# A change to a kernel

A Trainium2 kernel in Tile. Each change is traced through the code before it is run; then its result is given, and at the end why.

## The inputs

From the reference program:

~~~python
D_MODEL = 1024
BATCH = 1
SEQ = 128
DEPTH = 2
DEC_BATCH = 1
DEC_SEQ = 1024
PAST_LEN = 256
GRID_W = 64
GROUP_W = D_MODEL // 4
HEAD_DIM = 64
MLA_HEADS = GROUP_W // HEAD_DIM
MLA_NOPE = 64
MLA_ROPE = 32
MLA_VDIM = HEAD_DIM
MLA_KV_RANK = 128
MLA_QK = MLA_NOPE + MLA_ROPE
SWA_HEADS = GROUP_W // HEAD_DIM
SWA_KV_HEADS = 2
SWA_HD = HEAD_DIM
SWA_WINDOW = 128
SWA_BLOCK = 128
GDN_HEADS = GROUP_W // HEAD_DIM
GDN_DK = HEAD_DIM
GDN_DV = HEAD_DIM
GDN_CONV = 3
GDN_CHUNK = 64
HY_WIDTH = GROUP_W
HY_ORDER = 2
HY_CONV = 3
HY_BANDS = 8
HY_EMB = 1 + 2 * HY_BANDS
HY_FF = 64
D_FF = 4 * D_MODEL
Q_BLOCK = 128
ROPE_BASE = 10000.0
EPS = 1e-6
F32 = jnp.float32
IN_SIZES = (MLA_HEADS * MLA_QK, MLA_KV_RANK, MLA_ROPE,
            SWA_HEADS * SWA_HD, SWA_KV_HEADS * SWA_HD, SWA_KV_HEADS * SWA_HD,
            GDN_HEADS * (2 * GDN_DK + GDN_DV), GDN_HEADS * GDN_DV, 2 * GDN_HEADS, 2 * GDN_HEADS,
            (HY_ORDER + 1) * HY_WIDTH)
IN_COLS = sum(IN_SIZES)
~~~

The reference program's inputs, by name, type and shape:

~~~text
x_prompt: float32 [1, 128, 1024]
x_sample: float32 [1, 1024, 1024]
cache_mla_ckv: float32 [1, 2, 256, 128]
cache_mla_kpe: float32 [1, 2, 256, 32]
cache_swa_k: float32 [1, 2, 256, 2, 64]
cache_swa_v: float32 [1, 2, 256, 2, 64]
state_gdn: float32 [1, 2, 2, 4, 64, 64]
c: float32 [1, 1024]
c_ctx: float32 [1024]
w_ada: float32 [2, 1024, 6144]
b_ada: float32 [2, 6144]
g_pre_mix: float32 [2, 1024]
g_post_mix: float32 [2, 1024]
g_pre_mlp: float32 [2, 1024]
g_post_mlp: float32 [2, 1024]
w_in: float32 [2, 1024, 2864]
w_out: float32 [2, 1024, 1024]
mla_kv_norm: float32 [2, 128]
mla_w_ukv: float32 [2, 128, 512]
swa_sink: float32 [2, 4]
gdn_conv: float32 [2, 3, 768]
gdn_a_log: float32 [2, 2, 4]
gdn_dt_bias: float32 [2, 2, 4]
gdn_norm: float32 [2, 64]
hy_conv: float32 [2, 3, 768]
hy_w1: float32 [2, 17, 64]
hy_b1: float32 [2, 64]
hy_w2: float32 [2, 64, 64]
hy_b2: float32 [2, 64]
hy_w3: float32 [2, 64, 512]
hy_freq: float32 [2, 2, 64]
hy_decay: float32 [2, 512]
hy_bias: float32 [2, 2, 256]
mlp_w1: float32 [2, 1024, 4096]
mlp_w2: float32 [2, 4096, 1024]
~~~

## The kernel

This version passes the check below. Parts that the changes do not touch are left out, as marked.

~~~python
import contextlib
import itertools
import math
import numpy as np
import concourse.bass as bass
import concourse.bacc as bacc
import concourse.tile as tile
from concourse import mybir
from concourse.bass_utils import run_bass_kernel_spmd
F32 = mybir.dt.float32
F32R = mybir.dt.float32r
I32 = mybir.dt.int32
# ... lines 13 to 17 left out
DEPTH = 2
T = 1152
NT = 9
EPS = 1e-6
BIG = 1.0e30
# ... lines 23 to 26 left out
PL = 4
AT = 2
NCH = ((0, 384), (384, 384), (768, 384))
def shape_constants():
    f = np.float32
    c = {}
    c["ident"] = np.eye(128, dtype=f)
    i = np.arange(128)
    same = (i[:, None] // 64) == (i[None, :] // 64)
    c["tri"] = np.concatenate([same & (i[:, None] <= i[None, :]), same & (i[:, None] >= i[None, :]),
# ... lines 37 to 43 stand in the diff
    def angles(dim):
        n = dim // 4
        inv = (f(10000.0) ** (-np.arange(n, dtype=f) / f(n))).astype(f)
        t = np.arange(1024)
        a = np.concatenate([(t // 64).astype(f)[:, None] * inv, (t % 64).astype(f)[:, None] * inv], -1)
        return np.cos(a).astype(f), np.sin(a).astype(f)
    def rope_rows(dim):
        co, si = angles(dim)
        C = np.repeat(co, 2, 1).T
        S = np.repeat(si, 2, 1).T * np.where(np.arange(dim) % 2 == 0, -1.0, 1.0)[:, None]
        r = 128 // dim
        return np.tile(C, (r, 1)), np.tile(S, (r, 1))
    c["rope_a"] = np.stack(rope_rows(32), 0).astype(f)
    c["rope_b"] = np.stack(rope_rows(64), 0).astype(f)
    co, si = angles(32)
    C = np.repeat(co, 2, 1)
    S = np.repeat(si, 2, 1) * np.where(np.arange(32) % 2 == 0, -1.0, 1.0)[None, :]
    c["rope_k"] = np.stack([C, S], 0).reshape(2, 8, 128, 32).transpose(2, 0, 1, 3).astype(f)
    def feats(L):
        t = np.arange(L, dtype=f)
        w = (f(2.0 * math.pi) * t / f(L)).astype(f)
        bands = np.linspace(1e-4, 7, 8, dtype=f)
        a = (w[:, None] * bands).astype(f)
        return np.concatenate([(t / f(L - 1))[:, None], np.cos(a), -np.sin(a)], -1).T.astype(f)
    c["feats"] = np.concatenate([feats(1024), feats(128)], 1)
    dist = lambda L: -np.abs(np.arange(L) - L // 2).astype(f) / f(L / 2)
    c["ndist"] = np.concatenate([dist(1024).reshape(8, 128), dist(128).reshape(1, 128)], 0).T.astype(f)
    n2 = np.arange(128, dtype=np.float64)
# ... lines 72 to 78 left out
        dr, di = np.cos(th.T) * wgt, np.sin(th.T) * wgt
        iv += [dr, -di] + ([] if k1 in (0, 6) else [di, dr])
    c["fwd"] = np.stack(fw, 1).astype(f)
    c["inv"] = np.stack(iv, 1).astype(f)
    th = 2 * math.pi * np.outer(np.arange(128), np.arange(97)) / 192
    c["fwdp"] = np.stack([np.cos(th), -np.sin(th)], 1).astype(f)
    th = 2 * math.pi * np.outer(np.arange(97), np.arange(64, 192)) / 192
    wgt = np.where((np.arange(97) == 0) | (np.arange(97) == 96), 1.0, 2.0)[:, None] / 192
    c["invp"] = np.concatenate([np.stack([np.cos(th) * wgt, -np.sin(th) * wgt], 1), np.zeros((31, 2, 128))], 0).astype(f)
    return {k: np.ascontiguousarray(v) for k, v in c.items()}
def cols_in(w_in):
    o = {}
    p = 0
    for n, s in (("mq", 384), ("ckv", 128), ("kpe", 32), ("sq", 256), ("sk", 128), ("sv", 128),
                 ("gqkv", 768), ("gz", 256), ("ga", 8), ("gb", 8), ("hu", 768)):
        o[n] = np.arange(p, p + s)
# ... lines 95 to 101 left out
    B = np.concatenate([o["ga"], o["gb"], o["kpe"]])
    wa = w_in[:, :, np.concatenate(A)].reshape(DEPTH, 8, 128, 22, 128).transpose(0, 3, 2, 1, 4)
    wb = w_in[:, :, B].reshape(DEPTH, 8, 128, 48).transpose(0, 2, 1, 3)
    return wa, wb
def layouts(inp):
    a = {k: np.asarray(v) for k, v in inp.items()}
    o = {}
    o["x"] = np.concatenate([a["x_sample"][0], a["x_prompt"][0]], 0)
    o["cond"] = np.stack([a["c"][0], a["c_ctx"]], 0).reshape(2, 8, 128).transpose(2, 1, 0)
# ... lines 111 to 131 left out
    o["g_norm"] = np.concatenate([a["gdn_norm"]] * 2, 1)[:, :, None]
# ... lines 133 to 136 left out
    o["hy_pp"] = np.stack([a["hy_b1"], a["hy_freq"][:, 0], a["hy_b2"], a["hy_freq"][:, 1]], -1)
# ... lines 138 to 140 left out
def bc(ap, n):
    return ap.unsqueeze(len(ap.shape)).broadcast_to(list(ap.shape) + [n])
class Trunk:
    def __init__(self, tc, I, O, dbg=None, stop=None):
        self.tc, self.nc, self.I, self.O = tc, tc.nc, I, O
# ... lines 146 to 150 left out
    def nm(self, s):
        self.n += 1
        return f"{s}_{self.n}"
    def W(self, shape=(T,), dt=F32, name="w", tag=None):
        tag = tag or self.small
        return self.pw[tag].tile([128] + list(shape), dt, tag=tag, name=self.nm(name))
    def H(self, shape=(512,), dt=F32, name="h", tag="H"):
        return self.pw[tag].tile([128] + list(shape), dt, tag=tag, name=self.nm(name))
    def P(self, shape=(512,), name="ps", tag="P"):
        if tag == "Q":
            self.turn = 1 - self.turn
            tag = "QO"[self.turn]
            tag = "q" if tag == "Q" else "O"
        elif tag == "S":
            tag = "q"
        return self.pp[tag].tile([128] + list(shape), F32, tag=tag, name=self.nm(name))
    def S(self, shape, name, bufs=2, dt=F32, p=128):
        return self.psm.tile([p] + list(shape), dt, tag=name, name=self.nm(name), bufs=bufs)
    def C(self, shape, name, src=None):
        t = self.pc.tile([128] + list(shape), F32, tag=name, name=name)
        if src is not None:
            self.nc.sync.dma_start(out=t, in_=src)
        return t
    def dram(self, shape, name):
        return self.pd.tile(list(shape), F32, tag=name, name=name)
# ... lines 176 to 178 left out
    def mm(self, out, l, r, start=True, stop=True):
        self.last = self.nc.tensor.matmul(out, l, r, start=start, stop=stop, skip_group_check=True)
# ... lines 181 to 192 left out
    def lo_of(self, lo, x, hi):
        self.nc.vector.tensor_tensor(out=lo, in0=x, in1=hi.bitcast(F32), op=ALU.subtract)
        return lo
    def load_rows(self, src, name, tag):
        hi = self.W((1024,), F32R, name + "h", tag[0])
        lo = self.W((1024,), F32R, name + "l", tag[1])
        for q in (slice(0, 512), slice(512, 1024)):
            st = self.H(name=name, tag="T")
            self.nc.sync.dma_start(out=st, in_=src[:, q])
            self.nc.scalar.copy(out=hi[:, q], in_=st)
            self.lo_of(lo[:, q], st, hi[:, q])
        return hi, lo
    def load_cols(self, src, name):
        parts = []
        for q in range(2):
# ... lines 208 to 210 left out
            self.nc.scalar.copy(out=hi, in_=st)
            parts.append((hi, self.lo_of(self.H((4, 128), F32R, name + "l", "L"), st, hi)))
        return lambda k: [x[:, k % 4] for x in parts[k // 4]]
    def bcs(self, ap, shape):
        while len(ap.shape) < len(shape):
            ap = ap.unsqueeze(1)
        return ap.broadcast_to(list(shape))
    def rsqrt_small(self, out, ss, scale, eps=EPS, gs=False):
        V = self.nc.vector
        n = math.prod(ss.shape[1:])
        if n <= 2:
            V.tensor_scalar(out=out, in0=ss, scalar1=scale, scalar2=eps, op0=ALU.mult, op1=ALU.add)
# ... lines 223 to 225 left out
        V.tensor_scalar(out=y, in0=ss, scalar1=scale, scalar2=eps, op0=ALU.mult, op1=ALU.add)
        V.tensor_scalar(out=g.bitcast(I32), in0=y.bitcast(I32), scalar1=-0.5, scalar2=1597463007.0, op0=ALU.mult, op1=ALU.add)
# ... lines 228 to 238 left out
    def exp_small(self, out, x, gs=False):
        V = self.nc.vector
        t, k, a, r = (self.like(x, c, gs) for c in "tkar")
        M, hi = 1.5 * 2 ** 23, 0.693359375
        V.tensor_scalar(out=t, in0=x, scalar1=-87.0, scalar2=88.0, op0=ALU.max, op1=ALU.min)
        V.tensor_scalar(out=k, in0=t, scalar1=1.0 / math.log(2.0), scalar2=M, op0=ALU.mult, op1=ALU.add)
        V.tensor_scalar(out=k, in0=k, scalar1=M, scalar2=None, op0=ALU.subtract)
        V.scalar_tensor_tensor(out=r, in0=k, scalar=-hi, in1=t, op0=ALU.mult, op1=ALU.add)
        V.scalar_tensor_tensor(out=r, in0=k, scalar=hi - math.log(2.0), in1=r, op0=ALU.mult, op1=ALU.add)
        V.tensor_scalar(out=k.bitcast(I32), in0=k, scalar1=127.0, scalar2=8388608.0, op0=ALU.add, op1=ALU.mult)
        V.tensor_scalar(out=a, in0=r, scalar1=1.0 / 5040, scalar2=None, op0=ALU.mult)
        for n in (720.0, 120.0, 24.0, 6.0, 2.0, 1.0):
            V.scalar_tensor_tensor(out=a, in0=a, scalar=1.0 / n, in1=r, op0=ALU.add, op1=ALU.mult)
        V.scalar_tensor_tensor(out=out, in0=a, scalar=1.0, in1=k, op0=ALU.add, op1=ALU.mult)
    def build(self):
        tc, nc = self.tc, self.nc
        with tc.tile_pool(name="dram", bufs=1, space=bass.MemoryType.DRAM) as self.pd, \
# ... lines 256 to 259 left out
            self.pw = {n: pool(n, k) for n, k in (("A", 12), ("B", 12), ("C", 5), ("D", 4), ("T", 4), ("L", 8), ("H", 6))}
# ... lines 261 to 266 left out
    def consts(self):
        I, nc = self.I, self.nc
        cond = self.C((8, 2), "condraw", I["cond"])
        self.cst = self.C((8, 32), "cst")
        nc.vector.memset(self.cst, 0.0)
        nc.scalar.activation(out=self.cst[:, :, 0:2], in_=cond, func=AF.Silu)
        self.ident = self.C((128,), "ident", I["ident"])
        self.mhalf = self.C((1,), "mhalf")
        nc.vector.memset(self.mhalf, -0.5)
        self.mod = [self.C((3, 8, 2, 2), f"mod{l}") for l in range(DEPTH)]
        self.AB = [self.C((2, 8, 2), f"ab{l}") for l in range(DEPTH)]
        self.gvec = {}
        self.bada = [self.C((48,), "bada0", I["b_ada"][0])]
        self.gvec["g_pre_mix", 0] = self.C((8,), "g_pre_mix0", I["g_pre_mix"][0])
    def scratch(self):
        self.fscr = self.dram((128, T), "fscr")
        self.hscr = self.dram((DEPTH, 2, 7, 128, 512), "hscr")
        self.hpscr = self.dram((DEPTH, 97, 2, 512), "hpscr")
# ... lines 285 to 291 stand in the diff
        self.kscr = self.dram((DEPTH, 2, 2, 128, 1408), "kscr")
        self.krscr = self.dram((DEPTH, 2, 32, 1408), "krscr")
        self.vascr = self.dram((DEPTH, 4, 11, 128, 128), "vascr")
        self.qscr = self.dram((DEPTH, 2, 2, 128, T), "qscr")
        self.qrscr = self.dram((DEPTH, 2, 128, T), "qrscr")
        self.skscr = self.dram((DEPTH, 2, 128, 1408), "skscr")
        self.svscr = self.dram((DEPTH, 2, 11, 128, 128), "svscr")
        self.sqscr = self.dram((DEPTH, 2, 2, 128, T), "sqscr")
        self.mscr = self.dram((DEPTH, 8, 2048), "mscr")
# ... lines 301 to 307 stand in the diff
        self.grow = self.dram((DEPTH, 2, 2, 8, 128), "grow")
    def late_consts(self):
        I, nc = self.I, self.nc
        for n in ("g_pre_mix", "g_post_mix", "g_pre_mlp", "g_post_mlp"):
            for l in range(DEPTH):
                if (n, l) not in self.gvec:
                    self.gvec[n, l] = self.C((8,), f"{n}{l}", I[n][l])
        self.bada.append(self.C((48,), "bada1", I["b_ada"][1]))
        self.krow = self.dram((1, 1408), "krowd")
# ... lines 317 to 319 left out
        nc.scalar.copy(out=kr[0:32], in_=st[0:32])
        nc.sync.dma_start(out=self.krow.rearrange("o (p c) -> (o p) c", p=32), in_=kr[0:32, 0:44].bitcast(F32))
    def ada(self, l, g, tag="T"):
        nc = self.nc
        ps = self.P(name="ada")
        for kt in range(8):
            for h in range(4):
                w = self.H(name="wada", tag=tag[h % len(tag)])
                i = nc.sync.dma_start(out=w, in_=self.I["w_ada"][l, kt, :, g * 2048 + h * 512:g * 2048 + (h + 1) * 512])
                self.mm(ps[32 * h:32 * h + 32, :], self.cst[:, kt], w, kt == 0, kt == 7)
# ... lines 330 to 332 left out
        row = self.H(name="adarow")
        nc.scalar.copy(out=row, in_=ps)
# ... lines 335 to 337 left out
        for half in range(2):
            o = self.mod[l][:, g, half * 4:half * 4 + 4]
            b = self.bada[l].rearrange("p (g s h b) -> p g s h b", g=3, s=2, h=2)[:, g, :, half].rearrange("p s b -> p b s")
            nc.vector.tensor_tensor(out=o, in0=pt[:, :, :, half, 0:2], in1=bc(b, 2), op=ALU.add)
# ... lines 342 to 350 left out
    def gate_rows(self, l, which):
# ... lines 352 to 358 left out
        nc.scalar.copy(out=r[:16], in_=pt[:16])
        nc.sync.dma_start(out=self.grow[l, which].rearrange("c k d -> (c k) d"), in_=r[:16])
    def gate_tile(self, l, which, cond, tag):
        src = self.grow[l, which, cond].rearrange("k d -> (k d)").unsqueeze(0).broadcast_to([128, 1024])
        t = [self.H(name="gate", tag=tag) if tag in "TLH" else None for _ in range(2)]
# ... lines 364 to 379 left out
    def rows(self, x):
        r = self.rstd_of(x, "pre")
        self.nc.scalar.activation(out=x[0], in_=x[0], func=AF.Copy, scale=r)
        self.nc.vector.tensor_scalar(out=x[1], in0=x[1], scalar1=r, scalar2=None, op0=ALU.mult)
        return x
    def norm_transpose(self, tags, A, B, psum="Q"):
# ... lines 386 to 388 left out
        def group(g, xs):
            o = 384 * g
            sl = slice(o, o + 384)
            for k in range(8):
# ... lines 393 to 396 left out
                for c, a, b in ((0, 0, 384 if g < 2 else 256), (1, 256, 384)):
                    if c == 0 or g == 2:
                        nc.scalar.activation(out=h[:, a:b], in_=pt[:, a:b], func=AF.Identity,
                                             bias=B[:, k, c:c + 1], scale=A[:, k, c:c + 1])
                nc.vector.tensor_copy(out=hi[k][:, sl], in_=h[:, :384])
                E = nc.gpsimd if k % PL == PL - 1 else nc.vector
                E.tensor_tensor(out=lo[k][:, sl], in0=h[:, :384], in1=hi[k][:, sl].bitcast(F32), op=ALU.subtract)
# ... lines 404 to 412 left out
    def proj_tile(self, l, j, hi, lo, sink, w=None):
        w = w or self.load_cols(self.I["wa"][l, j], "wa")
        for a, n in NCH:
# ... lines 416 to 418 left out
            sink(ps[:, :n], slice(a, a + n))
# ... lines 420 to 432 left out
        self.nc.scalar.copy(out=hi, in_=ps)
        self.nc.vector.tensor_tensor(out=lo, in0=ps, in1=hi.bitcast(F32), op=ALU.subtract)
    def rope_rows(self, x, tab, c):
        nc = self.nc
        C, S, sh = (self.H(name=n) for n in ("rC", "rS", "rsh"))
# ... lines 438 to 443 left out
    def mla_keys(self, l, gab, ckv):
        nc, I = self.nc, self.I
        V = nc.vector
# ... lines 447 to 461 left out
        cc = w[:, 864:1120].rearrange("p (t c) -> p t c", t=2)
        V.tensor_copy(out=kp[:, 10], in_=gab[:, 8, 16:48])
# ... lines 464 to 482 left out
        for m0, mn in ((0, 4), (4, 4), (8, 3)):
# ... lines 484 to 514 left out
        nc, I = self.nc, self.I
# ... lines 516 to 522 left out
        for m0, mn in ((0, 4), (4, 4), (8, 1)):
# ... lines 524 to 544 left out
    def weigh(self, ps, n, scale, V, po, first, last, sub=None, tag=None):
# ... lines 546 to 549 left out
        nc.scalar.copy(out=eh[:, :n], in_=e[:, :n])
        self.lo_of(el[:, :n], e[:, :n], eh[:, :n])
        for v, (dst, cols) in zip(V, sub or [(po[:, :n], slice(0, n))]):
# ... lines 553 to 564 left out
    def finish(self, parts, outs, wait=(3, 5)):
# ... lines 566 to 594 left out
        self.nc.scalar.copy(out=t[a], in_=po[b])
# ... lines 596 to 601 left out
        nc.scalar.copy(out=r[:n], in_=pt[:n])
# ... lines 603 to 607 left out
    def mla_prep(self, l, h):
        nc = self.nc
        tag = self.gdn_tag if h == 2 else self.big
        Q = [self.W(dt=F32R, name="Q", tag=tag) for _ in range(2)]
        K = [self.W(dt=F32R, name="K", tag=tag) for _ in range(2)]
        V = self.W((9, 128), F32R, name="VA", tag=tag)
        E = self.H((128,), F32R, name="vE")
# ... lines 615 to 644 left out
        self.row = nc.sync.dma_start(out=Q[0][96:97, 0:1024].bitcast(F32), in_=self.mscr[l, h:h + 1, 0:1024])
        yield
    def mla_main(self, l, h, job):
        Q, K, V, E = job
        o = self.H(name="o")
        parts = []
        for b in range(2):
            q = [x[:, 512 * b:512 * b + 512] for x in Q]
            po = self.P(name="O", tag="O")
# ... lines 654 to 671 left out
    def mla_prompt(self, l):
        nc = self.nc
        s = slice(1024, T)
        Q, K = (self.W((2, 4, 128), F32R, name=n, tag=self.big) for n in "QK")
        Q, K = ([x[:, i] for i in range(2)] for x in (Q, K))
        V = self.H((4, 128), F32R, name="V")
# ... lines 678 to 698 left out
        po = self.P((4, 128), name="O")
# ... lines 700 to 729 left out
        nc.scalar.copy(out=pm, in_=st)
        return pm
    def swa_prep(self, l, g, sk, pm):
        nc, I = self.nc, self.I
        V = nc.vector
# ... lines 735 to 737 left out
        VA = tile("sVA")
        Q2 = [x[:, 0:1024].rearrange("p (i c) -> p i c", i=2) for x in qt]
        Q, QL = Q2[:2], Q2[2:]
        E = [x[:, 1024:T] for x in qt[:3]]
# ... lines 742 to 763 left out
        for t in range(8):
            m0, m1 = max(t - 1, 0), min(t + 2, 8)
# ... lines 766 to 781 left out
        V.tensor_tensor(out=mx[:, 0], in0=mx[:, 0], in1=mx[:, 1], op=ALU.max)
# ... lines 783 to 788 left out
    def swa_main(self, l, g, job):
        nc, I = self.nc, self.I
        K, K1, Q, QL, VA, E, pm, es = job
        for B2 in range(2):
            parts = []
            o = self.H(name="o")
            for B in (2 * B2, 2 * B2 + 1):
                c0 = (B % 2) * 256
                po = self.P((2, 256), name="sO", tag="O")
# ... lines 798 to 800 left out
                for ki, (m, q0, n) in enumerate(keys):
                    a, b, v = (x[:, m * 128:m * 128 + 128] if m < 9 else E[i] for i, x in ((0, K), (2, K1), (1, VA)))
                    qs = slice(c0 + q0, c0 + q0 + n)
# ... lines 804 to 826 left out
    def swa_prompt(self, l, sk):
        nc, I = self.nc, self.I
        s = slice(1024, T)
        KV = self.W((6, 128), F32R, name="spK", tag=self.big)
        K, V = KV[:, 0:4], KV[:, 4:6]
        Q2 = self.W((2, 4, 128), F32R, name="spQ", tag=self.big)
        Q, QL = Q2[:, 0], Q2[:, 1]
# ... lines 834 to 855 left out
        po = self.P((4, 128), name="sO")
# ... lines 857 to 860 left out
        e = self.weigh(ps.rearrange("p h c -> p (h c)"), 512, 0.125, [V[:, g] for g in range(2)], None, True, True,
                       [(po[:, 2 * g:2 * g + 2], slice(256 * g, 256 * g + 256)) for g in range(2)])
        yield
        o = self.H(name="o")
        self.fold(po.rearrange("p h c -> p (h c)"), o, 0)
        self.finish([(o, e, es)], [(self.oscr[l, 2:4, :, s].rearrange("k (a r) c -> r (k a) c", a=2), o[:64].rearrange("r (h c) -> r h c", h=4))])
        yield
    def attention(self, l, first):
# ... lines 869 to 876 left out
        while "other" not in self.done:
            yield AT
        next(preps[1])
        yield from first
        for i in range(6):
            next(preps[i + 2], None)
            main = self.mla_main(l, i, self.job[i]) if i < 4 else self.swa_main(l, i - 4, self.job[i])
            for _ in weave([(main, 1), (preps[i + 1], PR)] + ([(beside[i], 0.3)] if i in beside else [])):
                yield AT
# ... lines 886 to 888 left out
    def gdn_shared(self, l, gab, tag):
        nc, I = self.nc, self.I
        al = self.S((8,), "al", 1)
        db = self.S((8,), "db", 1)
        with self.tc.issue_after(self.lead.ins):
            nc.sync.dma_start(out=al, in_=I["a_log"][l].broadcast_to([128, 8]))
            nc.sync.dma_start(out=db, in_=I["dt_bias"][l].broadcast_to([128, 8]))
        ea = self.S((8,), "ea", 1)
        self.exp_small(ea, al)
        mid = lambda v: v.unsqueeze(1).broadcast_to([128, 9, 8])
        V = nc.vector
        tmp = self.W((6, 9, 8), name="gsh", tag=tag)
        z, na, u, t, r, w = (tmp[:, i] for i in range(6))
        g = self.S((9, 8), "gg", 1)
        be = self.S((9, 8), "gbe", 1)
        V.tensor_tensor(out=z, in0=gab[:, :, 0:8], in1=mid(db), op=ALU.add)
        V.tensor_scalar(out=na, in0=z, scalar1=-1.0, scalar2=None, op0=ALU.mult)
        V.tensor_tensor(out=na, in0=na, in1=z, op=ALU.min)
        self.exp_small(u, na)
        V.tensor_scalar(out=r, in0=u, scalar1=2.0, scalar2=None, op0=ALU.add)
        V.reciprocal(out=r, in_=r)
        V.tensor_tensor(out=t, in0=u, in1=r, op=ALU.mult)
        V.tensor_tensor(out=w, in0=t, in1=t, op=ALU.mult)
        V.tensor_scalar(out=r, in0=w, scalar1=2.0 / 17.0, scalar2=2.0 / 15.0, op0=ALU.mult, op1=ALU.add)
# ... lines 913 to 915 left out
        V.tensor_tensor(out=r, in0=r, in1=t, op=ALU.mult)
        V.scalar_tensor_tensor(out=z, in0=z, scalar=0.0, in1=r, op0=ALU.max, op1=ALU.add)
        V.scalar_tensor_tensor(out=g, in0=z, scalar=-1.0, in1=mid(ea), op0=ALU.mult, op1=ALU.mult)
        nb = na
        V.tensor_scalar(out=nb, in0=gab[:, :, 8:16], scalar1=-1.0, scalar2=None, op0=ALU.mult)
        self.exp_small(be, nb)
        V.tensor_scalar(out=be, in0=be, scalar1=1.0, scalar2=None, op0=ALU.add)
        V.reciprocal(out=be, in_=be)
        return g.rearrange("p m (d h) -> p m d h", d=2), be.rearrange("p m (d h) -> p m d h", d=2)
    def to_tok(self, src, dst=None, sq=None, tag="Q"):
        nc = self.nc
        for m0, mn in ((0, 4), (4, 4), (8, 1)):
            pt = self.P((4, 128), "tt", tag)
            for j in range(mn):
                self.tr(pt[:, j], src[:, (m0 + j) * 128:(m0 + j + 1) * 128])
            if dst is not None:
                nc.scalar.copy(out=dst[:, m0:m0 + mn], in_=pt[:, :mn])
            if sq is not None:
                nc.scalar.activation(out=sq[:, m0:m0 + mn], in_=pt[:, :mn], func=AF.Square)
    def gdn_prep(self, l, p, g, be, tag):
        nc, I = self.nc, self.I
        V = nc.vector
        W = lambda name, shape=(9, 2, 64): self.W(shape, name=name, tag=tag)
        small = lambda n: self.S((9, 2, 2), n, 2)
        hs = slice(2 * p, 2 * p + 2)
        g = g[:, :, :, hs]
        fl = lambda t: t.rearrange("p m h d -> p m (h d)")
        half = lambda i: slice(64 * i, 64 * i + 64)
        groups = ((0, 4), (4, 4), (8, 1))
        kT, vT, qT = (W(n, (T,)) for n in ("kT", "vT", "qT"))
        for x, j in ((kT, 2 + p), (vT, 4 + p), (qT, p)):
# ... lines 947 to 950 left out
        V.tensor_reduce(out=ssq[:, 0], in_=sq, axis=AX.X, op=ALU.add)
        self.to_tok(qT, None, fl(sq))
        V.tensor_reduce(out=ssq[:, 1], in_=sq, axis=AX.X, op=ALU.add)
        self.to_tok(vT, fl(vtok))
        yield
        rr = self.S((2, 9, 2), "rr", 2)
        self.rsqrt_small(rr, ssq, 1.0, gs=True)
        rk = rr[:, 0]
        rkb = rk.unsqueeze(2).broadcast_to([128, 9, 2, 2])
        beta = small("beta")
        V.tensor_copy(out=beta, in_=be[:, :, :, hs])
        pd = self.P((3, 9, 4), "dec", "Q")
        gc = small("gcp")
        V.tensor_copy(out=gc, in_=g)
        pdv = pd.rearrange("p k m (d h) -> p k m d h", d=2)
        for k in range(2):
            self.mm(pdv[:, 0, :, k], self.tri[:, 128 * k:128 * k + 128], gc[:, :, k])
            self.mm(pdv[:, 1 + k], self.tri[:, 256 + k:257 + k].broadcast_to([128, 128]), gc)
        d = small("dcol")
        V.tensor_copy(out=d, in_=pdv[:, 0])
        rowt = self.S((2, 2, 9, 2), "rows", 1)
        rows = rowt.rearrange("p k d m h -> p k m d h")
        V.tensor_copy(out=rows[:, 0], in_=d)
# ... lines 974 to 979 stand in the diff
        nc.scalar.copy(out=rs[:72], in_=pr[:72])
        rscr = self.dram((2, 2, 9, 2, 128), f"rscr{l}{p}")
        nc.sync.dma_start(out=rscr.rearrange("k d m h t -> (k d m h) t"), in_=rs[:72])
        ekd = small("ekd")
        V.tensor_tensor(out=ekd, in0=eo, in1=rows[:, 1], op=ALU.mult)
        ekt = small("ekt")
        for a in range(2):
            V.tensor_tensor(out=ekt[half(a)], in0=pdv[half(a), 1 + a], in1=d[half(a)], op=ALU.subtract)
        self.exp_small(ekt, ekt, True)
        V.tensor_tensor(out=ekt, in0=ekt, in1=rkb, op=ALU.mult)
        tl = self.S((9, 2, 2), "tl", 2)
        for h in range(2):
            V.tensor_copy(out=tl[half(h)].rearrange("p m a d -> p a m d"), in_=pdv[half(h), 1:3, :, :, h])
        self.exp_small(tl, tl, True)
        yield
        KK, KQ = W("KK"), W("KQ")
        for m0, mn in groups:
            for h in range(2):
                pk = self.P((4, 2, 64), "kk", "Q")
                r = half(h)
                for mi in range(mn):
                    for a in range(2):
                        c = slice((m0 + mi) * 128 + a * 64, (m0 + mi) * 128 + a * 64 + 64)
                        self.mm(pk[half(a), mi, 0], kT[r, c], kT[r, c])
                        self.mm(pk[half(a), mi, 1], kT[r, c], qT[r, c])
                for kind, t in ((0, KK), (1, KQ)):
                    V.tensor_tensor(out=t[:, m0:m0 + mn, h], in0=pk[:, :mn, kind], in1=bc(rk[:, m0:m0 + mn, h], 64), op=ALU.mult)
        yield
        AQ, AT = [], []
# ... lines 1009 to 1015 stand in the diff
                t = W("Q")
                for a in range(2):
                    src = rscr[kind, dr, :, :, half(a)].rearrange("m h t -> (m h) t").unsqueeze(0).broadcast_to([64, 18, 64])
                    nc.sync.dma_start(out=t[half(a)].rearrange("p m h c -> p (m h) c"), in_=src)
                R.append(t)
            V.tensor_tensor(out=R[0], in0=R[0], in1=M1, op=ALU.add)
            nc.scalar.activation(out=R[0], in_=R[0], func=AF.Exp)
            V.tensor_tensor(out=R[1], in0=R[1], in1=KK, op=ALU.mult)
            V.tensor_tensor(out=R[1], in0=R[1], in1=R[0], op=ALU.mult)
            for a in range(2):
                for b in range(2):
                    r0 = a * 64 + b * 32
                    nc.sync.dma_start(out=ascr[dr, a, b].rearrange("q s c -> s q c"),
                                      in_=R[1][r0:r0 + 32, :, :, b * 32:b * 32 + 32].rearrange("p m h c -> p (m h) c"))
            V.tensor_tensor(out=R[0], in0=R[0], in1=KQ, op=ALU.mult)
            AQ.append(R[0])
            AT.append(R[1])
# ... lines 1033 to 1064 stand in the diff
            nc.gpsimd.memset(NT, 0.0)
            for a in range(2):
                for b in range(2):
# ... lines 1068 to 1077 stand in the diff
                pg = self.P((9, 32), "G", "Q")
                for m in range(9):
                    for dr in range(2):
                        ab, bb = dr * 32, 32 - dr * 32
                        for a in range(2):
                            ra = slice(a * 64 + ab, a * 64 + ab + 32)
                            rb = slice(a * 64 + bb, a * 64 + bb + 32)
                            if st == 0:
                                self.mm(pg[rb, m], AT[dr][ra, m, h, bb:bb + 32], NaT[ra, m, h])
                            else:
                                self.mm(pg[ra, m], G[rb, h, m], NTm[dr][rb, m, h, bb:bb + 32])
                if st == 0:
                    V.tensor_copy(out=G[:, h], in_=pg[:, :9])
                else:
                    for dr in range(2):
                        for a in range(2):
                            ra = slice(a * 64 + dr * 32, a * 64 + dr * 32 + 32)
                            bb = 32 - dr * 32
                            nc.scalar.activation(out=NTm[dr][ra, :, h, bb:bb + 32], in_=pg[ra, :9], func=AF.Copy, scale=-1.0)
            yield
        WT = []
        for dr in range(2):
            kd = W("kd")
            nc.gpsimd.tensor_tensor(out=kd, in0=ktok, in1=bc(ekd[:, :, dr], 64), op=ALU.mult)
            wt = W("WT", (9, 128))
            for a in range(2):
                for m0, mn in ((0, 8), (8, 1)):
                    pw = self.P((8, 64), "wt", "Q")
                    for mi in range(mn):
                        for h in range(2):
                            self.mm(pw[half(h), mi], kd[half(a), m0 + mi, h], NTm[dr][half(a), m0 + mi, h])
                    nc.scalar.activation(out=wt[:, m0:m0 + mn, half(a)], in_=pw[:, :mn], func=AF.Copy, scale=-1.0)
            WT.append(wt)
            yield
        UV = [W("UV", (9, 128)) for _ in range(2)]
        for dr in range(2):
            vb = W("vb")
            nc.gpsimd.tensor_tensor(out=vb, in0=vtok, in1=bc(beta[:, :, dr], 64), op=ALU.mult)
            for m0, mn in groups:
                pu = self.P((4, 2, 64), "uv", "Q")
                for mi in range(mn):
                    for a in range(2):
                        for h in range(2):
                            self.mm(pu[half(a), mi if dr == 0 else mn - 1 - mi, h], NTm[dr][half(a), m0 + mi, h], vb[half(a), m0 + mi, h])
                i0 = m0 if dr == 0 or m0 == 8 else 8 - m0 - mn
                for a in range(2):
                    nc.scalar.copy(out=UV[a ^ dr][half(a), i0:i0 + mn], in_=pu[half(a), :mn].rearrange("p m h c -> p m (h c)"))
            yield
        kt = []
        for dr in range(2):
# ... lines 1128 to 1134 stand in the diff
                    nc.sync.dma_start(out=self.sscr[l, dr, :, :, i].rearrange("m p c -> p m c"), in_=t)
                nc.sync.dma_start(out=self.suscr[l, :, :, dr].rearrange("m p c -> p m c"), in_=UV[dr])
        yield
    def gdn_scan(self, l, tag):
        nc, I = self.nc, self.I
        V = nc.vector
        W = lambda name, shape=(9, 2, 64): self.W(shape, name=name, tag=tag)
        half = lambda i: slice(64 * i, 64 * i + 64)
        P = self.pair
        qT = [W("qT", (T,)), P[1]["qT"]]
        nc.sync.dma_start(out=qT[0], in_=self.gscr[l, 0])
        spans, part = {}, {}
        for base, nch in ((0, 16), (16, 2)):
            Sp = self.S((2, 2, 2, 64), "St%d" % base, 1)
# ... lines 1149 to 1163 left out
        def scan(base, i):
            Sp, nch = spans[base]
            St, S2 = Sp[:, i % 2], Sp[:, 1 - i % 2]
            s = base + i
            E = part[s // 2]
            ch = [(dr, n // 2, n % 2, half(n % 2)) for dr, n in ((0, s), (1, base + nch - 1 - i))]
            def op(p, k, dr, m):
                if p == 0:
                    j = 384 * dr + 128 * ("WT", "kt", "AQ").index(k)
                    return E[:, j:j + 128]
                t = P[1][k][dr][:, m]
                return t if k == "WT" else t.rearrange("p h c -> p (h c)")
            dec = self.S((2, 2, 64), "sdec", 1)
# ... lines 1177 to 1215 stand in the diff
            scan(0, i)
            if i < 2:
                scan(16, i)
            if i % 2 == 0 and i < 14:
                load(i // 2 + 1)
            yield
        for p in range(2):
            for dr in range(2):
                nc.sync.dma_start(out=self.O["n_st"][0, l, dr, 2 * p:2 * p + 2].rearrange("h k v -> (h k) v"),
                                  in_=spans[16][0][:, 0, dr, p])
        gn = self.S((1,), "gnrm", 2)
# ... lines 1227 to 1238 stand in the diff
            sq = W("sq")
            nc.scalar.activation(out=sq, in_=o, func=AF.Square)
            ss = self.S((9, 2), "oss", 1)
            V.tensor_reduce(out=ss, in_=sq, axis=AX.X, op=ALU.add)
            c2 = self.S((9, 2), "oc2", 1)
            V.tensor_tensor(out=c2, in0=rq, in1=rq, op=ALU.mult)
            V.scalar_tensor_tensor(out=ss, in0=ss, scalar=1.0 / 64.0, in1=c2, op0=ALU.mult, op1=ALU.mult)
            f = self.S((9, 2), "of", 1)
            self.rsqrt_small(f, ss, 1.0 / 64.0, gs=True)
            V.scalar_tensor_tensor(out=f, in0=rq, scalar=0.125, in1=f, op0=ALU.mult, op1=ALU.mult)
# ... lines 1249 to 1251 left out
            for m0, mn in ((0, 4), (4, 4), (8, 1)):
                pt = self.P((4, 128), "oT", "Q")
                for j in range(mn):
                    self.tr(pt[:, j], o[:, m0 + j].rearrange("p h d -> p (h d)"))
                c = slice(m0 * 128, (m0 + mn) * 128)
                V.scalar_tensor_tensor(out=gz[:, c], in0=pt[:, :mn].rearrange("p m t -> p (m t)"), scalar=gn, in1=gz[:, c],
# ... lines 1258 to 1261 left out
    def dft_mats(self, name, tag):
        out = []
        for q in range(3):
            t = self.W((8, 128), name=name, tag=tag)
            self.nc.sync.dma_start(out=t, in_=self.I[name][:, 8 * q:8 * q + 8])
            out.append(t)
        return lambda b: out[b // 8][:, b % 8]
    def dft12(self, S0, S1, tag):
        nc = self.nc
        V = nc.vector
# ... lines 1272 to 1276 left out
        ad, sb = ALU.add, ALU.subtract
# ... lines 1278 to 1314 left out
    def hy_sines(self, tag):
        nc, I = self.nc, self.I
        V = nc.vector
# ... lines 1318 to 1322 left out
        for l in range(DEPTH):
            q = slice(64 * l, 64 * l + 64)
            for dst, src in ((w1[:17, q], I["hy_w1"][l]), (w2[q, q], I["hy_w2"][l]), (pp[q], I["hy_pp"][l])):
                nc.sync.dma_start(out=dst, in_=src)
        for st, w in ((0, w1[:17]), (1, w2)):
            a = self.W(name="hya", tag=tag)
            for c0, n in NCH:
                ps = self.P(name="hy")
                self.mm(ps[:, :n], w, h[:w.shape[0], c0:c0 + n])
                V.tensor_scalar(out=a[:, c0:c0 + n], in0=ps[:, :n], scalar1=pp[:, 2 * st:2 * st + 1],
# ... lines 1333 to 1336 left out
            V.tensor_scalar(out=k, in0=k, scalar1=M, scalar2=None, op0=ALU.subtract)
# ... lines 1338 to 1344 left out
    def hy_filters(self, l, h, mats, big, psum):
        nc, I = self.nc, self.I
        V = nc.vector
        p = slice(64 * l, 64 * l + 64)
# ... lines 1349 to 1353 left out
        for dst, src in ((dec, I["hy_decay"][l].broadcast_to([128, 512])), (nd, I["ndist"]),
                         (w3[p], I["hy_w3"][l]), (fp, I["fwdp"])):
# ... lines 1356 to 1360 left out
        for o in range(2):
            q = slice(256 * o, 256 * o + 256)
            S = [self.W((4, 256), name="hS", tag=big) for _ in range(2)]
# ... lines 1364 to 1384 left out
        V.tensor_tensor(out=hp[64:65], in0=hp[64:65], in1=b[64:65], op=ALU.add)
# ... lines 1386 to 1393 left out
    def long_conv(self, l, o, S, fwd, inv, ahead):
        nc = self.nc
        V = nc.vector
# ... lines 1397 to 1399 left out
        for i, k1 in enumerate((0, 6, 3, 1, 5, 2, 4)):
            H = self.H((2, 256), name="Hs")
# ... lines 1402 to 1432 left out
        nc.scalar.copy(out=e0[:, 0], in_=ps[:, 1])
# ... lines 1434 to 1452 left out
        ap, am, cc, dd = (f1[:, i] for i in range(4))
# ... lines 1454 to 1484 left out
    def prompt_conv(self, l, o, v, hp, fwdp, invp):
        nc = self.nc
        V = nc.vector
# ... lines 1488 to 1491 left out
        H = hp[:97, :, 256 * o:256 * o + 256]
        V.tensor_tensor(out=t[:97, 0:2], in0=ps[:97], in1=H, op=ALU.mult)
        V.tensor_tensor(out=t[:97, 2], in0=ps[:97, 0], in1=H[:, 1], op=ALU.mult)
        V.tensor_tensor(out=t[:97, 3], in0=ps[:97, 1], in1=H[:, 0], op=ALU.mult)
        y = self.W((2, 256), name="py", tag=self.big)
        V.tensor_tensor(out=y[:97, 0], in0=t[:97, 0], in1=t[:97, 1], op=ALU.subtract)
        V.tensor_tensor(out=y[:97, 1], in0=t[:97, 2], in1=t[:97, 3], op=ALU.add)
        po = self.P((256,), name="py", tag="P")
# ... lines 1500 to 1502 left out
    def hyena(self, l, oT, ahead):
# ... lines 1504 to 1523 left out
        for o in range(2):
            conv = self.long_conv(l, o, cur, fwd, inv, ahead)
            for i, t in enumerate(conv):
                if i == 1:
                    po = self.prompt_conv(l, o, z, hp, fwdp, invp)
# ... lines 1529 to 1536 left out
        for _ in range(24):
            ahead()
        for c in range(2):
            q = slice(128 * c, 128 * c + 128)
            for m0, src in ((0, cur[0]), (4, cur[1]), (8, z.unsqueeze(1))):
                mn = 4 if m0 < 8 else 1
# ... lines 1543 to 1549 left out
        for m0, mn in ((0, 4), (4, 4), (8, 1)):
# ... lines 1551 to 1575 left out
    def post(self, halves, x, gate, out=None):
        nc = self.nc
        r = self.rstd_of(halves, "post")
        for n in range(2):
            tmp = out[n] if out else self.H(name="ptmp")
# ... lines 1581 to 1635 left out
        nc.scalar.copy(out=w[0], in_=st)
        self.lo_of(w[1], st, w[0])
        return w, self.load_cols(self.I["wa"][l, 2], "wa")
    def proj_first(self, l, hi, lo, w):
# ... lines 1640 to 1645 left out
        def step(q):
# ... lines 1647 to 1665 left out
        self.nc.scalar.copy(out=h, in_=x)
        return h, self.lo_of(self.W(dt=F32R, name="pl"), x, h)
    def proj_gdn(self, l, hi, lo, tiles, gcw, first=None):
# ... lines 1669 to 1689 left out
        nc, I = self.nc, self.I
# ... lines 1691 to 1738 left out
        after = iter(())
# ... lines 1740 to 1773 left out
        for _ in weave(gens):
            pass
    def layer(self, l):
        I, nc = self.I, self.nc
# ... lines 1778 to 1816 left out
        step, end = self.proj_first(l, hi, lo, w)
        for q in range(3):
            rows = xs[3 * q:3 * q + 3] if l == 0 else [self.rows(self.tail(t)) for t in range(3 * q, 3 * q + 3)]
# ... lines 1820 to 1872 left out
        A, B = self.pre_scale(l, 1)
# ... lines 1874 to 1938 left out
def kernel(**inputs):
# ... lines 1940 to 1942 left out
    I = {k: nc.dram_tensor("in_" + k, v.shape, mybir.dt.from_np(v.dtype), kind="ExternalInput").ap()
         for k, v in arrays.items()}
    O = {k: nc.dram_tensor("out_" + k, s, F32, kind="ExternalOutput").ap() for k, s in OUTS}
# ... lines 1946 to 1949 left out
~~~

## The check

Each version is built for the chip and then run in the instruction-level simulator with its race detector on. The run must end, and the outputs must be finite and agree with the reference within bounds. A version can fail by a data race, a semaphore race, a deadlock, NaN or inf, wrong values, a read of memory that it has not written, or a refusal by the build. The simulator fills memory that was never written with NaN and refuses most reads of bytes that still belong to an earlier tile. Tile gives a tile its slot at its first write; tiles of one tag take their slots in the order in which the code first writes them, while other ready work may be reordered; a deadlock over slots is found when the kernel is built. The race detector takes semaphore waits and drains, with what follows from them, as order. Queue order serves between TensorE's matmuls and transposes, except in the row-tile case below; on another engine it does not order a compute instruction's write after an earlier compute instruction's read, whatever the distance. It also counts as data races, when nothing orders them, two engines on one PSUM bank and 32-partition quadrant, reads included; two matmuls from different row tiles of one tiling mode into one bank and quadrant; and two Pool instructions in which different Q7 cores both read or both write the same 16 partitions, the cores being counted from each operand's start partition. A wait on an engine's compute instruction covers its earlier compute instructions. Most reads of SBUF or PSUM bytes last written under another tensor's name are refused, padding included.

## Change 1, to the kernel above

~~~diff
--- before.py
+++ after.py
@@ -37,7 +37,9 @@
                                i[:, None] < 64, i[:, None] >= 64], 1).astype(f)
     s = i[:, None] % 64
     cc = np.arange(64)[None, :]
-    c["gmask"] = np.stack([np.where(cc >= s, 0.0, -BIG), np.where(cc <= s, 0.0, -BIG)], 1).astype(f)
+    r, e = i[:, None] % 32, np.arange(32)[None, :]
+    off = [(r >= 16) & (e < 16), (r < 16) & (e >= 16)]
+    c["gmask"] = np.stack([np.concatenate([np.where(k, 0.0, -BIG), o], 1) for k, o in zip((cc >= s, cc <= s), off)], 1).astype(f)
     j = np.arange(128)[None, :]
     q = i[:, None]
     c["pmask"] = np.stack([np.eye(128), np.where(j >= q, 0.0, -BIG), np.zeros((128, 128)), np.where(j <= q, 0.0, -BIG)], 1).astype(f)
@@ -285,7 +287,7 @@
     def more_consts(self):
         I, nc = self.I, self.nc
         self.tri = self.C((258,), "tri", I["tri"])
-        self.gmask = self.C((2, 64), "gmask", I["gmask"])
+        self.gmask = self.C((2, 96), "gmask", I["gmask"])
         self.ones = self.C((1,), "ones")
         nc.vector.memset(self.ones, 1.0)
         self.xres = self.dram((T, D), "xres")
@@ -301,7 +303,7 @@
         self.gscr = self.dram((DEPTH, 6, 128, T), "gscr")
         self.uscr = self.dram((DEPTH, 3, 9, 128, 256), "uscr")
         self.sscr = self.dram((DEPTH, 2, 9, 128, 3, 128), "sscr")
-        self.goscr = self.dram((DEPTH, 2, 128, 9, 128), "goscr")
+        self.goscr = self.dram((DEPTH, 2, 2, 128, 9, 128), "goscr")
         self.suscr = self.dram((DEPTH, 9, 128, 2, 128), "suscr")
         self.zscr = self.dram((DEPTH, 2, 128, T), "zscr")
         self.oscr = self.dram((DEPTH, 8, 128, T), "oscr")
@@ -974,6 +976,11 @@
         V.tensor_tensor(out=rows[:, 1], in0=beta, in1=rkb, op=ALU.mult)
         eo = small("eo")
         self.exp_small(eo, d, True)
+        eos = self.S((2, 9, 2), "eos", 2)
+        for a in range(2):
+            nc.gpsimd.tensor_copy(out=eos[half(a), a], in_=eo[half(a), :, 0])
+            for m in range(9):
+                nc.gpsimd.tensor_copy(out=eos[half(a), 1 - a, 7 - m if m < 8 else 8], in_=eo[half(a), m, 1])
         pr = self.P((128,), "rowT", "Q")
         self.tr(pr[:72], rowt.rearrange("p k d m h -> p (k d m h)"))
         rs = self.S((128,), "rowS", 1)
@@ -1009,7 +1016,7 @@
         ascr = self.dram((2, 2, 2, 18, 32, 32), f"ascr{l}{p}")
         for dr in range(2):
             M1 = W("M1")
-            nc.gpsimd.tensor_tensor(out=M1, in0=self.gmask[:, dr].unsqueeze(1).unsqueeze(1).broadcast_to([128, 9, 2, 64]),
+            nc.gpsimd.tensor_tensor(out=M1, in0=self.gmask[:, dr, 0:64].unsqueeze(1).unsqueeze(1).broadcast_to([128, 9, 2, 64]),
                                     in1=bc(d[:, :, dr], 64), op=ALU.subtract)
             R = []
             for kind in range(2):
@@ -1033,32 +1040,35 @@
             yield
         nscr = self.dram((2, 2, 2, 2, 18, 32, 32), f"nscr{l}{p}")
         U, N = [], []
+        blocks = lambda t: t[:72].rearrange("p (e x) -> p e x", e=2)[:, :, 0:512].rearrange("p e (r c) -> p e r c", c=32)[:, :, :, 0:16]
         for dr in range(2):
-            U.append(W("U", (32, 32)))
-            nc.sync.dma_start(out=U[dr][:72].rearrange("p s c -> p (s c)"), in_=ascr[dr].rearrange("a b q s c -> (a b q) (s c)"))
-            N.append(W("N", (32, 32)))
+            U.append(W("U", (1056,)))
+            nc.sync.dma_start(out=U[dr][:72, 0:1024], in_=ascr[dr].rearrange("a b q s c -> (a b q) (s c)"))
+            N.append(W("N", (1056,)))
             nc.gpsimd.memset(N[dr][:72], 0.0)
-            nc.gpsimd.memset(N[dr][:72].rearrange("p r c -> p (r c)")[:, 0:1024:33], 1.0)
-        tmp = W("tmp", (2, 256))
-        for step in range(31):
+            nc.gpsimd.memset(N[dr][:72, 0:1024:33], 1.0)
+        UB, NB = [blocks(t) for t in U], [blocks(t) for t in N]
+        tmp = W("tmp", (2, 128))
+        for step in range(15):
             for dr in range(2):
-                j = step if dr == 0 else 31 - step
-                r0, r1, i0, i1 = (0, j + 1, j + 1, 32) if dr == 0 else (j, 32, 0, j)
+                j = step if dr == 0 else 15 - step
+                r0, r1, i0, i1 = (0, j + 1, j + 1, 16) if dr == 0 else (j, 16, 0, j)
                 nr, ni = r1 - r0, i1 - i0
-                tv = tmp[:72, dr, :nr * ni].rearrange("p (r i) -> p r i", i=ni)
+                tv = tmp[:72, dr, :2 * nr * ni].rearrange("p (e r i) -> p e r i", e=2, i=ni)
                 E = V if dr == 0 else nc.gpsimd
-                E.tensor_tensor(out=tv, in0=N[dr][:72, r0:r1, j:j + 1].broadcast_to([72, nr, ni]),
-                                in1=U[dr][:72, j:j + 1, i0:i1].broadcast_to([72, nr, ni]), op=ALU.mult)
-                E.tensor_tensor(out=N[dr][:72, r0:r1, i0:i1], in0=N[dr][:72, r0:r1, i0:i1], in1=tv, op=ALU.subtract)
+                E.tensor_tensor(out=tv, in0=NB[dr][:, :, r0:r1, j:j + 1].broadcast_to([72, 2, nr, ni]),
+                                in1=UB[dr][:, :, j:j + 1, i0:i1].broadcast_to([72, 2, nr, ni]), op=ALU.mult)
+                E.tensor_tensor(out=NB[dr][:, :, r0:r1, i0:i1], in0=NB[dr][:, :, r0:r1, i0:i1], in1=tv, op=ALU.subtract)
             if step % 4 == 3:
                 yield
         for dr in range(2):
             Tb = W("Tb", (32, 32))
-            nc.scalar.copy(out=Tb[:72], in_=N[dr][:72].rearrange("p r c -> p c r"))
-            nc.sync.dma_start(out=nscr[dr, 0].rearrange("a b q s c -> (a b q) (s c)"), in_=N[dr][:72].rearrange("p r c -> p (r c)"))
+            nc.scalar.copy(out=Tb[:72], in_=N[dr][:72, 0:1024].rearrange("p (r c) -> p c r", c=32))
+            nc.sync.dma_start(out=nscr[dr, 0].rearrange("a b q s c -> (a b q) (s c)"), in_=N[dr][:72, 0:1024])
             nc.sync.dma_start(out=nscr[dr, 1].rearrange("a b q s c -> (a b q) (s c)"), in_=Tb[:72].rearrange("p r c -> p (r c)"))
         X = W("NaTG", (2, 9, 2, 32))
         NaT, G = X[:, 0], X[:, 1].rearrange("p m h c -> p h m c")
+        ND, G1 = W("NdT", (2, 9, 2, 32)), W("G1", (2, 2, 9, 32))
         NTm = []
         for dr in range(2):
             NT = W("NT")
@@ -1068,10 +1078,36 @@
                     r0 = a * 64 + b * 32
                     nc.sync.dma_start(out=NT[r0:r0 + 32, :, :, b * 32:b * 32 + 32].rearrange("p m h c -> p (m h) c"),
                                       in_=nscr[dr, 0, a, b].rearrange("q s c -> s q c"))
-                r0 = a * 64 + dr * 32
-                nc.sync.dma_start(out=NaT[r0:r0 + 32].rearrange("p m h c -> p (m h) c"),
-                                  in_=nscr[dr, 1, a, dr].rearrange("q s c -> s q c"))
+                    for dst in [ND[:, dr]] + ([NaT] if b == dr else []):
+                        nc.sync.dma_start(out=dst[r0:r0 + 32].rearrange("p m h c -> p (m h) c"),
+                                          in_=nscr[dr, 1, a, b].rearrange("q s c -> s q c"))
             NTm.append(NT)
+        yield
+        quarters = [(slice(32 * i, 32 * i + 32), 32 * (i % 2), 32 * (i % 2) + 32) for i in range(4)]
+        for dr in range(2):
+            for h in range(2):
+                pg = self.P((9, 32), "G", "Q")
+                for m in range(9):
+                    for r, c0, c1 in quarters:
+                        self.mm(pg[r, m], AT[dr][r, m, h, c0:c1], ND[r, dr, m, h])
+                V.tensor_tensor(out=G1[:, dr, h], in0=pg[:, :9], in1=self.gmask[:, dr, 64:96].unsqueeze(1).broadcast_to([128, 9, 32]), op=ALU.mult)
+        yield
+        for h in range(2):
+            pg = self.P((9, 32), "G", "Q")
+            for m in range(9):
+                for r, c0, c1 in quarters:
+                    dr = c0 // 32
+                    self.mm(pg[r, m], NTm[dr][r, m, h, c0:c1], G1[r, dr, h, m])
+            V.tensor_tensor(out=NaT[:, :, h], in0=NaT[:, :, h], in1=pg[:, :9], op=ALU.subtract)
+        for dr in range(2):
+            for h in range(2):
+                for m0, mn in ((0, 5), (5, 4)):
+                    pg = self.P((5, 64), "G", "Q")
+                    for mi in range(mn):
+                        for r, c0, c1 in quarters:
+                            self.mm(pg[r, mi], G1[r, dr, h, m0 + mi], NTm[dr][r, m0 + mi, h])
+                    nt = NTm[dr][:, m0:m0 + mn, h]
+                    V.tensor_tensor(out=nt, in0=nt, in1=pg[:, :mn], op=ALU.subtract)
         yield
         for st in range(2):
             for h in range(2):
@@ -1128,7 +1164,7 @@
             t = W("kt")
             nc.gpsimd.tensor_tensor(out=t, in0=ktok, in1=bc(ekt[:, :, dr], 64), op=ALU.mult)
             kt.append(t)
-        self.pair[p] = dict(WT=WT, UV=UV, kt=kt, AQ=AQ, qT=qT, tl=tl, eo=eo, q2=rr[:, 1])
+        self.pair[p] = dict(WT=WT, UV=UV, kt=kt, AQ=AQ, qT=qT, tl=tl, eo=eos, q2=rr[:, 1])
         if p == 0:
             for dr in range(2):
                 for i, t in enumerate((WT[dr], fl(kt[dr]), fl(AQ[dr]))):
@@ -1177,39 +1213,39 @@
             for dr, m, a, ra in ch:
                 for p in range(2):
                     nc.scalar.activation(out=dec[:, dr, p], in_=St[:, dr, p], func=AF.Copy, scale=P[p]["tl"][:, m, a, dr:dr + 1])
-            pu = [self.P((2, 3, 64), "u", "Q") for _ in range(2)]
+            pu = [self.P((3, 2, 64), "u", "Q") for _ in range(2)]
             for k in range(2):
                 for p in range(2):
                     for dr, m, a, ra in ch:
                         for h in range(2):
                             w = op(p, "WT", dr, m)[half(h), ra] if k == 0 else qT[p][half(h), m * 128 + 64 * a:m * 128 + 64 * a + 64]
-                            self.mm(pu[h][ra, p, k], w, St[half(h), dr, p], k == 0 and p == 0, k == 1)
+                            self.mm(pu[h][ra, k, p], w, St[half(h), dr, p], k == 0 and p == 0, k == 1)
+            uv = [E[:, 768 + 128 * (s % 2):896 + 128 * (s % 2)], P[1]["UV"][s % 2][:, s // 2]]
             u = self.S((2, 2, 64), "u", 1)
             for h in range(2):
                 for p in range(2):
-                    uv = E[:, 768 + 128 * (s % 2):896 + 128 * (s % 2)] if p == 0 else P[1]["UV"][s % 2][:, s // 2]
-                    V.tensor_tensor(out=u[:, h, p], in0=pu[h][:, p, 0], in1=uv[:, half(h)], op=ALU.add)
+                    V.tensor_tensor(out=u[:, p, h], in0=pu[h][:, 0, p], in1=uv[p][:, half(h)], op=ALU.add)
             for dr, m, a, ra in ch:
                 ds = self.P((2, 64), "dS", "Q")
                 for p in range(2):
                     for h in range(2):
-                        self.mm(ds[half(h), p], op(p, "kt", dr, m)[ra, half(h)], u[ra, h, p], p == 0, p == 1)
+                        self.mm(ds[half(h), p], op(p, "kt", dr, m)[ra, half(h)], u[ra, p, h], p == 0, p == 1)
                 V.tensor_tensor(out=S2[:, dr], in0=dec[:, dr], in1=ds, op=ALU.add)
             for p in range(2):
                 for dr, m, a, ra in ch:
                     for h in range(2):
-                        self.mm(pu[h][ra, p, 2], op(p, "AQ", dr, m)[ra, half(h)], u[ra, h, p], False, True)
-            for dr, m, a, ra in ch:
+                        self.mm(pu[h][ra, 2, p], op(p, "AQ", dr, m)[ra, half(h)], u[ra, p, h], False, True)
+            for p in range(2):
                 for h in range(2):
-                    for p in range(2):
-                        t = op(0, "AQ", dr, m)[ra, half(h)] if p == 0 else P[1]["AQ"][dr][ra, m, h]
-                        qs, au = pu[h][ra, p, 1], pu[h][ra, p, 2]
-                        eo = P[p]["eo"][ra, m, dr, h:h + 1]
-                        nc.scalar.activation(out=t, in_=qs, func=AF.Copy, scale=eo)
-                        V.tensor_tensor(out=t, in0=t, in1=au, op=ALU.add)
+                    nc.scalar.activation(out=uv[p][:, half(h)], in_=pu[h][:, 1, p], func=AF.Copy, scale=P[p]["eo"][:, s % 2, s // 2, h:h + 1])
+                    V.tensor_tensor(out=uv[p][:, half(h)], in0=uv[p][:, half(h)], in1=pu[h][:, 2, p], op=ALU.add)
             if i % 2:
-                for dr, m, a, ra in ch:
-                    nc.sync.dma_start(out=self.goscr[l, dr, :, m], in_=op(0, "AQ", dr, m))
+                for p in range(2):
+                    for e in range(2):
+                        o = E[:, 768 + 128 * e:896 + 128 * e] if p == 0 else P[1]["UV"][e][:, s // 2]
+                        for dr, m, a, ra in ch:
+                            rows = half(e ^ dr)
+                            nc.sync.dma_start(out=self.goscr[l, p, dr, rows, m], in_=o[rows])
         load(8)
         load(0)
         for i in range(16):
@@ -1227,12 +1263,9 @@
         with self.tc.issue_after(self.lead.ins):
             nc.sync.dma_start(out=gn, in_=I["g_norm"][l])
         for p in range(2):
-            if p == 0:
-                a = [W("o") for _ in range(2)]
-                for dr in range(2):
-                    nc.sync.dma_start(out=a[dr].rearrange("p m h d -> p m (h d)"), in_=self.goscr[l, dr])
-            else:
-                a = P[1]["AQ"]
+            a = [W("o") for _ in range(2)]
+            for dr in range(2):
+                nc.sync.dma_start(out=a[dr].rearrange("p m h d -> p m (h d)"), in_=self.goscr[l, p, dr])
             o = a[0]
             nc.gpsimd.tensor_tensor(out=o, in0=o, in1=a[1], op=ALU.add)
             rq = P[p]["q2"]
~~~

### Trace

1. The hunks, in order.
- `gmask` grows to (128,2,96); columns 64:96 hold the 0/1 mask `off`.
- The `gmask` tile becomes (2,96).
- `goscr` gains a leading p index.
- New tile `eos` (2,9,2), written by Pool copies from `eo`.
- `M1` reads `gmask[:, dr, 0:64]`.
- `U`, `N` become (1056,); elimination runs 15 steps on two 16×16 blocks through `blocks`; `tmp` is (2,128).
- New tiles `ND`, `G1` under `tag`; DMAs fill `ND` and `NaT`.
- Three new matmul loops over `quarters` into PSUM tiles `pg`.
- `eo=eos` in `self.pair`.
- `scan`: `pu` index order, `u` index order, the output written in place into `uv`, stores to `goscr[l, p, dr, rows, m]`.
- The final part loads both p from `goscr`.

2. Mask shapes. `np.where(k, ...)` is (128,64), `o` is (128,32); concatenated 96 columns, stacked (128,2,96). This equals the tile shape, and `0:64` returns the old values.

3. Is `eos` fully written? a=0: partitions 0:64 get `[0]` for all m from dr 0, and `[1]` at 7..0 and 8 from dr 1. a=1: partitions 64:128 get `[1]` from dr 0 and `[0]` from dr 1. Every element is written once. Source and destination of each copy start at the same partition, so the same cores read and write. Copies of different a touch disjoint partitions.

4. Does `eos` match the scan? Step s=0, base 0: dr 0 has n=0, m=0, a=0; dr 1 has n=15, m=7, a=1. `eos[0:64, 0, 0]` is `eo[0:64, 0, dr0]`; `eos[64:128, 0, 0]` was written for 7-m=0, so m=7, dr 1. Right. s=1: dr 0 m=0, a=1; dr 1 n=14, m=7, a=0; `eos[0:64, 1, 0]` is `eo[0:64, 7, 1]`. Right. s=16: index 8, m=8 for both directions.

5. `blocks`. 1056 = 2×528, and 528 = 16×32+16 is element (16,16) of the 32×32 block. e=1 spans 528..1040; the highest address touched is 528+15×32+15 = 1023. `U` is loaded on 0:1024, so its unwritten tail is never read. `N` is cleared over all 1056. The largest `2*nr*ni` is 2×8×8 = 128, the size of `tmp[:, dr]`. 1056 floats is below T=1152, so the slot size stays. dr 1 runs j=15..1 with `ni`=j ≥ 1; dr 0 runs j=0..14 with `ni` ≥ 1.

6. `ND` and `G1` each hold 2×9×2×32 = 1152 floats, one slot. `ND[:, dr]` is loaded for all four (a,b), so all 128 partitions. `NaT` is loaded where b == dr, as before. `G1[:, dr, h]` is written for all four pairs before use.

7. Slots. Live under `tag` at the new loops: `qT`, `ktok`, `vtok`, two `AQ`, two `AT`, `X`, `ND`, `G1`, two `NT`: 12. `N` and `Tb` are released after their stores to `nscr`, which need none of these tiles. That fits a 12-slot tag exactly. Which tag is passed, and what else sits in it, is left out.

8. First new matmul loop. `self.mm(pg[r, m], AT[dr][r, m, h, c0:c1], ND[r, dr, m, h])`. For each m, r = 0:32, 32:64, 64:96, 96:128. Operands start at r, so the row tile is 0, 32, 64, 96; the output starts at r too. `pg` is 288 floats, one bank. Four row tiles write one bank, but each into its own quadrant, and a given quadrant always gets the same row tile. The check counts a race only for different row tiles on one bank and quadrant, so none arises. The Trainium skill, "TensorE: Matmul & The Clock Gate", allows tile positions 0/32/64/96 matching the operands' start partitions, which holds. Each matmul has start and stop set and covers its own columns; clearing written-bits leaves the data.

9. Second and third loops have the same structure: `pg[r, m]` from `NTm[dr][r,...]` and `G1[r, dr, h, m]`; `pg[r, mi]` with 64 columns, 320 floats, one bank. In the second, dr = c0//32 = i%2, matching `NaT` rows (b == dr). The loop reads `NTm` before the third rewrites it; these are tracked accesses of one tile. Each VectorE op has one PSUM input, inputs starting at partition 0.

10. The algebra. Per 32-block let U be the `AT` block, D the inverse of its diagonal 16-blocks, O its off block; the full inverse is D − D O D. Loop one gives Uᵀ Dᵀ. For dr 0, U is upper, so Oᵀ Dᵀ sits at rows ≥16, columns <16: `off[0]`. The part of Uᵀ from diagonal blocks lands in diagonal blocks and is masked. So G1 = Oᵀ Dᵀ = (D O)ᵀ; dr 1 mirrors with `off[1]`. Loop two: Dᵀ G1 = (D O D)ᵀ, subtracted from `NaT`. Loop three: G1ᵀ NT = D O D; the other 32 columns of `NT` are zero from its memset, so they stay zero. Both are right. The elimination reads U[j, i] only for i ≠ j, as the old code did.

11. `pu` is still 384 floats. The only start is k=0, p=0 per row range `ra`; the two `ra` of a step are opposite halves, so opposite quadrants. All later writes go to disjoint columns with bits clear and overwrite. `pu[h]` gets row tile `half(h)` for k=0,1 and row tile `ra` for k=2. For ra ≠ half(h) these are different row tiles on one quadrant. The k=2 matmuls wait on `u[ra, p, h]`. The first, p=0, waits on `u[:, 0, 0]`, the VectorE add that reads `pu[0][:, 0, 0]` in the bank just written; the Trainium skill, "PSUM — Partial Sum Buffer", requires guarding by bank, and that read follows all earlier matmuls into `pu[0]`. The `ds` matmuls, earlier in the code, also wait on all four `u` writes, and the k=2 matmuls into `pu[1]` themselves wait on `u[:, p, 1]`, whose add follows `pu[1]`'s last k=1 matmul. A wait covers earlier TensorE instructions, so order is established.

12. In-place `uv`. The ScalarE write to `uv[p][:, half(h)]` follows the VectorE read of the same bytes; Tile tracks it on one tile. ScalarE reads `pu[h][:, 1, p]` and VectorE `pu[h][:, 2, p]` in one bank; Tile serializes two engines on one bank within a tensor. Each `UV[e][:, s//2]` is consumed in one step only.

13. Stores. At odd i, s//2 is the same for both steps, and m for dr 1 is the same (15 and 14 give 7). At step parity e, dr 0 sits in half e and dr 1 in half 1−e: `half(e ^ dr)`. Over e both halves of every (p, dr, m) are written; i=1..15 covers m=0..7, base 16 at i=1 covers m=8. The final loads read only written bytes. `load` is left out; `E` stays live until its stores finish.

14. Final slots. p=1 now takes two `o` tiles, but `AQ`, `WT`, `kt`, `UV` of p=1 are released after the scan, so pressure falls.

15. No fault is shown by the printed lines. The riskiest new access is the four row tiles writing one `pg` bank, closed by `pg[r, m]` using the operands' own `r`. The open risk is the 12-tile peak of step 7 against an unseen tag. A pass is forecast.

Verdict before the run: it passes the check (chance of passing: 66 in 100).

### Result

The version passed the check.

## Why change 1 passed

A near version failed with a data race:

~~~text
PsumBankConflict: PSUM bank conflict (core 0): PE WRITE(o_756_5437) and the earlier PE WRITE(o_756_5437) both use PSUM bank 4, partitions 0-31, and nothing orders them: the earlier instruction is PE instruction #2902 and engine PE is only synchronized with PE instructions through #2868. PSUM collision: two Tensor Engine matmuls from different row tiles (stationary operands at SBUF partitions 0 and 64, tiling mode 64x64) write the same PSUM bank quadrant (partitions 0-63 and 0-63) without ordering. The PE array runs different row tiles of one tiling mode concurrently; on trn2 this is NRT error 1004 (PSUM_COLLISION) at 4 or more fp32 columns per matmul and silently wrong sums at 1-2 columns.
[cut]
~~~

From that version to this one:

~~~diff
--- before.py
+++ after.py
@@ -1214,15 +1214,16 @@
                 for p in range(2):
                     nc.scalar.activation(out=dec[:, dr, p], in_=St[:, dr, p], func=AF.Copy, scale=P[p]["tl"][:, m, a, dr:dr + 1])
-            pw, po = self.P((2, 2, 64), "u", "Q"), self.P((2, 2, 2, 64), "o", "Q")
-            for k, dst in ((0, pw), (1, po[:, 0])):
+            pu = [self.P((3, 2, 64), "u", "Q") for _ in range(2)]
+            for k in range(2):
                 for p in range(2):
                     for dr, m, a, ra in ch:
                         for h in range(2):
                             w = op(p, "WT", dr, m)[half(h), ra] if k == 0 else qT[p][half(h), m * 128 + 64 * a:m * 128 + 64 * a + 64]
-                            self.mm(dst[ra, p, h], w, St[half(h), dr, p], p == 0 and h == 0, True)
+                            self.mm(pu[h][ra, k, p], w, St[half(h), dr, p], k == 0 and p == 0, k == 1)
             uv = [E[:, 768 + 128 * (s % 2):896 + 128 * (s % 2)], P[1]["UV"][s % 2][:, s // 2]]
             u = self.S((2, 2, 64), "u", 1)
-            for p in range(2):
-                V.tensor_tensor(out=u[:, p], in0=pw[:, p], in1=uv[p].rearrange("p (h d) -> p h d", h=2), op=ALU.add)
+            for h in range(2):
+                for p in range(2):
+                    V.tensor_tensor(out=u[:, p, h], in0=pu[h][:, 0, p], in1=uv[p][:, half(h)], op=ALU.add)
             for dr, m, a, ra in ch:
                 ds = self.P((2, 64), "dS", "Q")
@@ -1234,9 +1235,9 @@
                 for dr, m, a, ra in ch:
                     for h in range(2):
-                        self.mm(po[ra, 1, p, h], op(p, "AQ", dr, m)[ra, half(h)], u[ra, p, h], False, True)
+                        self.mm(pu[h][ra, 2, p], op(p, "AQ", dr, m)[ra, half(h)], u[ra, p, h], False, True)
             for p in range(2):
                 for h in range(2):
-                    nc.scalar.activation(out=uv[p][:, half(h)], in_=po[:, 0, p, h], func=AF.Copy, scale=P[p]["eo"][:, s % 2, s // 2, h:h + 1])
-                V.tensor_tensor(out=uv[p], in0=uv[p], in1=po[:, 1, p].rearrange("p h d -> p (h d)"), op=ALU.add)
+                    nc.scalar.activation(out=uv[p][:, half(h)], in_=pu[h][:, 1, p], func=AF.Copy, scale=P[p]["eo"][:, s % 2, s // 2, h:h + 1])
+                    V.tensor_tensor(out=uv[p][:, half(h)], in0=uv[p][:, half(h)], in1=pu[h][:, 2, p], op=ALU.add)
             if i % 2:
                 for p in range(2):
~~~

The easiest place to break is `scan`, where a matmul's stationary operand starts at `half(h)` (row tile 0 or 64) while its output starts at `ra`.

The near version put both heads in one tile through `dst[ra, p, h]`. Its h=0 and h=1 matmuls, adjacent in the code, wrote one bank and the same partitions from different row tiles. The message names tile `o`, operands at partitions 0 and 64, output partitions 0-63 twice: this fits the h=0 and h=1 `qT` matmuls into `po[:, 0]`, the first writers of that tile in the code. The rule comes from the message and from the Trainium skill, "PSUM — Partial Sum Buffer": different row tiles of one tiling mode may not write one bank and quadrant unordered, and queue order does not serve.

`pu = [self.P((3, 2, 64), "u", "Q") for _ in range(2)]` with `pu[h][ra, k, p]` gives each head its own bank, so for k=0,1 a bank sees only row tile `half(h)`. The kernel before the change was protected by the same per-head pair.

The `pu[h][ra, 2, p]` matmuls use row tile `ra`, but each reads `u[ra, p, h]` and so waits on the VectorE add that reads `pu[h]`, which is ordered after the earlier writes to that bank.

In the new `quarters` loops, `pg[r, m]` shares `r` with its operands, so each quadrant gets one row tile. Chip behaviour: not run.

The trace in hindsight. Steps 8 and 11 decided it: one row tile per quadrant in `pg`, and one row tile per `pu[h]` bank until the waits on `u`. Step 15 ranked `pg` riskiest; the near version broke at the per-head split that step 11 had covered.



Step 7 rested on the left-out `tag` and its slot count; the build found no deadlock over slots, which settles that doubt. Step 13 rested on the left-out `load`, and step 10 assumed `AT` upper for dr 0, which `cc >= s` supports; the agreement with the reference settles both in the simulator.

To carry over. When a change merges or re-indexes PSUM tiles fed by matmuls on 64- or 32-partition operands, list for each bank and quadrant the operand start partitions that write it. Where two of one tiling mode differ, find the semaphore wait or an explicit drain between them, or a separate tile per row tile.
